# A change to a kernel

A Trainium2 kernel in raw Bass. Each change is traced through the code before it is run; then its result is given, and at the end why.

## The inputs

From the reference program:

~~~python
D_MODEL = 2048
BATCH = 1
SEQ = 512
DEPTH = 1
DEC_BATCH = 8
DEC_SEQ = 8
PAST_LEN = 4096
PAGE_SIZE = 128
N_META = 16
MIX_WIDTH = D_MODEL
GDN_HEAD_DIM = 128
GDN_HEADS = (MIX_WIDTH // 2) // GDN_HEAD_DIM
GDN_KEY_W = GDN_HEADS * GDN_HEAD_DIM
GDN_VAL_W = GDN_HEADS * GDN_HEAD_DIM
HG_HEAD_DIM = 128
HG_EXPAND = 128
HG_HEADS = (MIX_WIDTH - GDN_VAL_W) // HG_HEAD_DIM
HG_KEY_W = HG_HEADS * HG_EXPAND
HG_VAL_W = HG_HEADS * HG_HEAD_DIM
CONV_W = 4
CHUNK = 64
D_FF = 4 * D_MODEL
EPS = 1e-6
SPLIT_SIZES = (GDN_KEY_W, GDN_KEY_W, GDN_VAL_W, GDN_VAL_W, GDN_HEADS, GDN_HEADS,
               HG_KEY_W, HG_KEY_W, HG_VAL_W, HG_VAL_W)
N_IN = 2 * GDN_KEY_W + 2 * GDN_VAL_W + 2 * GDN_HEADS + 2 * HG_KEY_W + 2 * HG_VAL_W
kernel_name = "hymba_gdn_hgrn2_decoder_step"
_drawn_inputs = setup_inputs
def setup_inputs(seed: int = 0) -> dict:
    key = jax.random.key(seed)
    ks = jax.random.split(key, 20)
    f32 = jnp.float32
    nrm = lambda k, shape, s: jax.random.normal(k, shape, f32) * s
    dt = jnp.exp(jax.random.uniform(ks[9], (DEPTH, GDN_HEADS), f32)
                 * (math.log(0.1) - math.log(0.001)) + math.log(0.001))
    return {
        "x_prompt": nrm(ks[0], (BATCH, SEQ, D_MODEL), 1.0),
        "x_sample": nrm(ks[1], (DEC_BATCH, DEC_SEQ, D_MODEL), 1.0),
        "state_gdn_conv": nrm(ks[2], (DEPTH, DEC_BATCH, CONV_W - 1, 3 * GDN_KEY_W), 1.0),
        "state_gdn": nrm(ks[3], (DEPTH, DEC_BATCH, GDN_HEADS, GDN_HEAD_DIM, GDN_HEAD_DIM), 0.1),
        "state_hgrn": nrm(ks[4], (DEPTH, DEC_BATCH, HG_HEADS, HG_EXPAND, HG_HEAD_DIM), 0.5),
        "meta_tokens": nrm(ks[5], (N_META, D_MODEL), 1.0),
        "norm1_w": 1.0 + nrm(ks[6], (DEPTH, D_MODEL), 0.02),
        "w_in": nrm(ks[7], (DEPTH, D_MODEL, N_IN), D_MODEL ** -0.5),
        "conv_w": nrm(ks[8], (DEPTH, CONV_W, 3 * GDN_KEY_W), 0.5),
        "a_log": jnp.log(jax.random.uniform(ks[10], (DEPTH, GDN_HEADS), f32, 1.0, 16.0)),
        "dt_bias": dt + jnp.log(-jnp.expm1(-dt)),
        "gdn_norm_w": 1.0 + nrm(ks[11], (DEPTH, GDN_HEAD_DIM), 0.02),
        "hgrn_lb": nrm(ks[12], (DEPTH, HG_KEY_W), 0.1),
        "hgrn_norm_w": 1.0 + nrm(ks[13], (DEPTH, HG_HEAD_DIM), 0.02),
        "w_out": nrm(ks[14], (DEPTH, MIX_WIDTH, D_MODEL), MIX_WIDTH ** -0.5),
        "norm2_w": 1.0 + nrm(ks[15], (DEPTH, D_MODEL), 0.02),
        "w_up": nrm(ks[16], (DEPTH, D_MODEL, D_FF), D_MODEL ** -0.5),
        "w_down": nrm(ks[17], (DEPTH, D_FF, D_MODEL), D_FF ** -0.5),
        "final_norm_w": 1.0 + nrm(ks[18], (D_MODEL,), 0.02),
    }
def setup_inputs(seed=0):
    import zlib
    import numpy as np
    out = dict(_drawn_inputs(seed))
    spreads = {}
    factors = {'gdn_norm_w': 6.81, 'hgrn_norm_w': 6.804, 'norm2_w': 3.26, 'final_norm_w': 2.834}
    for name, (base, spread) in spreads.items():
        noise = np.random.default_rng([zlib.crc32(name.encode()), seed]).standard_normal(out[name].shape)
        drawn = base * np.exp(spread * noise) if base else spread * noise
        out[name] = __import__('jax').numpy.asarray(drawn.astype(out[name].dtype))
    for name, factor in factors.items():
        out[name] = (out[name] * factor).astype(out[name].dtype)
    return out
~~~

## The kernel

This version passes the check below. Parts that the changes do not touch are left out, as marked.

~~~python
from contextlib import ExitStack
import concourse.bass as bass
from concourse import mybir
F32 = mybir.dt.float32
F32R = mybir.dt.float32r
U8 = mybir.dt.uint8
ALU = mybir.AluOpType
ACT = mybir.ActivationFunctionType
AX = mybir.AxisListType
P = 128
D = 2048
KT = D // P
SB, ST = 8, 8
NS, NM, NP_ = SB * ST, 16, 512
T0 = NS + NM
N = T0 + NP_
HALF = N // 2
NW = 5
# ... lines 19 to 29 left out
UK = 8
# ... lines 31 to 33 left out
LEVELS = [1, 2, 4, 8, 16, 32, 64]
# ... lines 35 to 39 left out
CHUNKS = UP_PAIRS // KP
PAIRS = UP_PAIRS + CHUNKS * KP
BLOCKS = 6
IN_UNITS = 2 + 16 * HEADS
OUT_U0 = IN_UNITS
OUT_T0 = 1 + 8 * HEADS
MLP_U0 = OUT_U0 + 2 * KT
K_ORDER = list(range(KT))
MIX_GROUPS = [(0, 4), (4, 7), (8, 12), (12, 15)]
UB = [0, 1, 2, 4, 5, 6, 7]
BLOCK_AT = [2, 3, 0, 1, 4, 5]
LATE_SPLITS = {"l2": (8,), "l4": (9,), "l8": (10,), "l16": (11,), "l32": (12,), "l64": (13,), "o": (14,), "out": (15,)}
SPLITS_HI = {"gates": (7,), **LATE_SPLITS}
SPLITS_LO = {"gates_b": (7,), **LATE_SPLITS}
EARLY = 8
EARLY_HI = {"turn_v": 0, "diag": 1, "l2": 2, "l8": 3, "l32": 4, "l64": 5}
EARLY_LO = {"turn_k": 0, "diag": 1, "l2": 2, "l8": 3, "l32": 4, "l64": 5}
FILL_TO = {"gates": 7, "turn_v": 11, "turn_k": 16, "diag": 20, "l1": 24, "l2": 29, "l4": 34, "l8": 39, "l16": 45, "l32": 51,
           "l64": 56, "o": 60, "out": 64, "st0": 71}
OUT_STEPS = ([(0, k) for k in range(KP - 1)] + [(1, k) for k in range(4)] + [(0, KP - 1)] + [(1, k) for k in range(4, KP)]
             + [(q, k) for q in range(2, EARLY) for k in range(KP)]
             + [(q, k) for q in range(EARLY, 2 * EARLY) for k in range(KP, KT)]
             + [(q, k) for q in range(2 * EARLY, EARLY + KT) for k in range(KT)])
PART_AT = [(0, 288), (11520, 288), (576, 288), (1152, 288), (10592, 288), (12200, 288), (12776, 288), (11168, 2184)]
F_ORDER = ([f"{i}_{k}" for k in range(KP - 1) for i in range(3)]
           + ["0_7", "1_7", "3a", "3b", "2_7", "4", "5a", "5b", "6"])
VEC_ROWS = 3 * KT + HEADS + 2
def unit_of(p, i):
    return MLP_U0 + FORMS * p + i
def form_no(name):
    return F_ORDER.index(name) + 1
def ev_no(p, n):
    return 6 * p + n if p < UP_PAIRS else 6 * UP_PAIRS + FORMS * (p - UP_PAIRS) + n
def ev_end(p):
    return ev_no(p, 6 if p < UP_PAIRS else FORMS)
def last_unit(q):
    return q if q < 2 * EARLY else 2 * (q - EARLY) + 1
def unit_order(h, i):
    return {13: 14, 14: 13}.get(i, i) if h == HEADS - 1 else i
def out_done(q):
    return OUT_U0 + last_unit(q) + 1
STEPS = PAIRS - UP_PAIRS
FIRST_FORMS = len(F_ORDER) + FORMS
def window(p):
    return [(p - UP_PAIRS + i) % UP_PAIRS for i in range(KP)]
def block_loads(n):
    p = n // 4
    return 2 if p >= UP_PAIRS and p - UP_PAIRS + KP > UP_PAIRS else 1
def block_count(n):
    return 16 * sum(block_loads(m) for m in range(n % BLOCKS, n + 1, BLOCKS))
def step_forms(t, group):
    return FIRST_FORMS + 2 * (t - 1) + 1 + group
def w0(c):
    return 0 if c == 0 else T0 + P * (c - 1)
def wn(c):
    return T0 if c == 0 else P
MASK_STEPS = 5 + 2 + 4 + 5 + 4 + 1 + len(LEVELS) * (3 + NW) + NW
def settle(eng, spare, steps, name, h):
    i = steps.names.index(name)
    if i or not isinstance(h, int) or h:
        eng.wait_ge(steps.sem, h * steps.n + i)
    steps.done(eng.tensor_tensor(spare[:, 0:1], spare[:, 1:2], spare[:, 1:2], ALU.add), name)
class Steps:
    def __init__(self, sem, names):
        self.sem, self.names, self.n = sem, list(names), len(names)
        self.next = 0
        assert len(set(self.names)) == self.n
    def done(self, ins, name):
        assert self.names[self.next % self.n] == name, (self.names[self.next % self.n], name)
        self.next += 1
        ins.then_inc(self.sem, 1)
    def wait(self, eng, name, h):
        eng.wait_ge(self.sem, h * self.n + (self.names.index(name) + 1))
def spread(stages, first, last):
    n = len(stages)
    return {s: first + (i * (last - first)) // max(n - 1, 1) for i, s in enumerate(stages)}
INV = [b for b in LEVELS if b > 1]
T_STEPS = [f"{s}{b}" for b in INV[:-1] for s in ("p", "tp", "t")]
GDN_STAGES = {"gates": 0, "conv_out": 4, "norms": 15, "rows": 16, "scores": 20, "turn_v": 21, "turn_k": 22, "ws0": 23,
              "turn_r0": 24,
# ... lines 120 to 127 stand in the diff
             "one_lb", "dt", "clamp", "abs", "soft", "g", "b", "e_arg", "cols"]
GDN_PE = (["conv_in", "conv_out", "norms", "scores", "turn_v", "turn_k", "ws0", "turn_r0", "t1"] + T_STEPS
          + ["p64", "tp64", "vn0", "o0", "st0"] + [f"{s}_{c}" for c in range(1, NW) for s in ("ws", "vn", "st", "o")]
          + ["stb", "out"])
GDN_ACT = (["exp", "ln", "sig", "conv_out", "zexp", "zln", "zsig", "decay", "square", "eb", "rln", "rexp", "vt", "r0", "t1"] + [f"{s}{b}" for b in INV[:-1] for s in ("p", "t")] + ["p64", "vn0"]
           + [f"{s}_{c}" for c in range(1, NW) for s in ("vn", "o")] + ["osq", "oln", "oexp"])
GDN_DVE = (["conv_in", "conv_0", "conv_1", "conv_2", "last", "diff", "clamp", "zclamp", "qkv", "zs", "dm", "vb", "kn",
            "kb", "qn", "keb", "qe", "at", "qkd", "tt0", "tt1", "kd", "o0s", "r0"] + ["t2", "t4", "t8", "sb_scale", "t16", "t32"]
# ... lines 136 to 148 stand in the diff
    with ctx:
        def sb(name, shape, dt=F32, stack=ctx):
            return stack.enter_context(nc.sbuf_tensor(name, shape, dt))
        def sem(name):
            return ctx.enter_context(nc.semaphore(name))
        xT_dram = nc.dram_tensor("xT_scratch", [D, N], F32, kind="Internal").ap().rearrange("(k p) n -> p k n", p=P)
        mix_dram = nc.dram_tensor("mix_scratch", [D, N], F32, kind="Internal").ap().rearrange("(k p) n -> p k n", p=P)
        rows_dram = nc.dram_tensor("rows_scratch", [2, HEADS, N], F32, kind="Internal").ap()
        u_dram = nc.dram_tensor("u_forms", [UP_PAIRS, FORMS + 1, P, TH], F32, kind="Internal").ap()
        x1_dram = nc.dram_tensor("x1_scratch", [KP, P, 4, TH], F32, kind="Internal").ap()
        with ExitStack() as s:
            y = sb("y", [P, NW, D], stack=s)
        with ExitStack() as s:
            forms_b = sb("forms_b", [P, 4, 2, KP, TH], F32R, stack=s)
        h_hi = sb("h_hi", [P, KT, N], F32R)
        h_lo = sb("h_lo", [P, KT, N], F32R)
        w_raw = sb("w_raw", [P, RAW, UK, P])
        w_hi = sb("w_hi", [P, 2, UK, P], F32R)
        w_lo = sb("w_lo", [P, 2, UK, P], F32R)
        ident = sb("ident", [P, P])
        ones = sb("ones", [P, P])
        vecs = sb("vecs_t", [P, VEC_ROWS])
        norm2_w, lb_raw = vecs[:, KT:2 * KT], vecs[:, 2 * KT:2 * KT + HEADS]
        gdn_w, hg_w = (vecs[:, 2 * KT + HEADS + i:2 * KT + HEADS + i + 1] for i in range(2))
        final_w = vecs[:, 2 * KT + HEADS + 2:VEC_ROWS]
        eps = sb("eps", [P, 1])
        pool_spare, dve_spare = sb("pool_spare", [1, 4]), sb("dve_spare", [1, 2])
        rstd = sb("rstd", [P, N])
        with ExitStack() as s:
            x_tok = sb("x_tok", [P, NW, D], stack=s)
            xT = sb("xT", [P, KT, N], stack=s)
            conv_rows = sb("conv_rows", [TAPS * 3 * HEADS, P], stack=s)
            vec_rows = sb("vec_rows", [VEC_ROWS, P], stack=s)
            ssq = sb("ssq", [P, NW, 4], stack=s)
            ssum = sb("ssum", [P, NW], stack=s)
        diag = x_tok[:, 0, 0:NW * P].rearrange("p (a b) -> p a b", a=NW)
        with ExitStack() as s:
            part_mem = sb("part_mem", [P, 15536], stack=s)
        with ExitStack() as s:
            tmp = sb("tmp", [P, 12200], stack=s)
            u = sb("u", [P, 3, UW], stack=s)
            gz = sb("gz", [P, N], stack=s)
            hq, hf, hv, hz, ho = (sb(n, [P, N], stack=s) for n in ("hq", "hf", "hv", "hz", "ho"))
            last = sb("last", [P, (SB + 1) * PRE, 3], stack=s)
            hist_out = sb("hist_out", [3 * (SB + 1) * PRE, P], stack=s)
            state = sb("state", [P, SB, P], stack=s)
            hstate = sb("hstate", [P, SB, P], stack=s)
            beta_rows = sb("beta_rows", [16, N], stack=s)
            b_rows = sb("b_rows", [16, N], stack=s)
            b_col = sb("b_col", [P, NW, 16], stack=s)
            e_col = sb("e_col", [P, NW, 16], stack=s)
            lb = sb("lb", [P, HEADS], stack=s)
            one_lb = sb("one_lb", [P, HEADS], stack=s)
            lb_tmp = sb("lb_tmp", [P, 2, HEADS], stack=s)
            conv_w = sb("conv_w_t", [P, TAPS, 3, HEADS], stack=s)
            hist_in = sb("hist_in", [3 * SB * PRE, P], stack=s)
            masks = sb("masks", [P, len(LEVELS), P], stack=s)
            pmask = sb("pmask", [P, len(LEVELS), NW * 64], U8, stack=s)
            imask = sb("imask", [P, NW, P], U8, stack=s)
            causal = sb("causal", [P, NW, P], stack=s)
            seq_rows = sb("seq_rows", [P, SB + 1], stack=s)
            run = sb("run", [P, N], stack=s)
            dt_bias = sb("dt_bias_c", [16, 1], stack=s)
            a_exp = sb("a_exp", [16, 1], stack=s)
        top = [0]
        def at(*shape):
            n = 1
            for d in shape:
                n *= d
            v = tmp[:, top[0]:top[0] + n]
            top[0] += n
            assert top[0] <= 12200
            return v if len(shape) == 1 else v.rearrange("p (a b) -> p a b", a=shape[0])
        conv = at(3, CW)
        gate = at(3, CW)
        qkv = at(3, N)
        rs = at(2, N)
        aT, qkd, xl, tm, tT = (at(NW, P) for _ in range(5))
        pc = at(NW, 64)
        vbt = at(4, P)
        kdt = at(NW, P)
# ... lines 230 to 235 left out
        eb, qe = (conv_f[:, i * N:i * N + N] for i in range(1, 3))
        qe_keb = tmp[:, 2 * N:2 * N + 2 * 3 * CW].rearrange("p (a n) -> p a n", a=2)
        kb, vb, keb = (gate_f[:, i * N:i * N + N] for i in range(3))
        vx = gate_f[:, 0:(SB + 1) * P].rearrange("p (a b) -> p a b", a=SB + 1)
        beta_row, b_row = (t.rearrange("p a b -> p (a b)")[:, 0:N] for t in (kdt, tT))
# ... lines 241 to 290 left out
        mx = ctx.enter_context(nc.psum_tensor("mx", [P, 4, 512], F32))
# ... lines 292 to 369 left out
        hpe, hact, hdve = (Steps(sem("hg_pe"), HG_PE), Steps(sem("hg_act"), HG_ACT), Steps(sem("hg_dve"), HG_DVE))
# ... lines 371 to 373 left out
        dset = Steps(sem("dve_settled"), ["diag"] + [f"l{b}" for b in LEVELS])
# ... lines 375 to 384 left out
        def _(sp):
# ... lines 386 to 400 left out
            def head(h):
                for i in range(16):
                    j = unit_order(h, i)
                    col = (0 if j < 8 else HG0) + (j % 8) // 2 * GK
                    k0 = UK * (j % 2)
                    src = (w_in[:, k0:k0 + UK, col + h * P:col + h * P + P] if isinstance(h, int)
                           else w_in[:, k0:k0 + UK, bass.ds(h * P + col, P)])
# ... lines 408 to 411 left out
            def out_load(v):
                m, k0 = (v % EARLY, UK * (v // EARLY)) if v < 2 * EARLY else (v // 2, UK * (v % 2))
                load(w_out[:, k0:k0 + UK, m * P:m * P + P], OUT_U0 + v, (OUT_U0 + v) % RAW)
# ... lines 415 to 419 left out
            def mix_load(i):
                k0, k1 = MIX_GROUPS[i]
                sp.dma_start(raw[:, k0:k1, 0:NS], mix_dram[:, k0:k1, 0:NS]).then_inc(s_mixin[i], 16)
                sp.dma_start(raw[:, k0:k1, NS:TN], mix_dram[:, k0:k1, T0:N]).then_inc(s_mixin[i], 16)
# ... lines 424 to 455 left out
            for i, (k0, k1) in enumerate(((4, 5), (5, KP))):
                for j in range(2):
                    rows = slice(2 * k0 + j, 2 * k1 + j - 1, 2)
                    sp.dma_start(x1_half(j, 0)[:, k0:k1, 0:NS], xT_dram[:, rows, 0:NS]).then_inc(s_xT[i], 16)
                    sp.dma_start(x1_half(j, 0)[:, k0:k1, NS:TH], xT_dram[:, rows, T0:NM + TH]).then_inc(s_xT[i], 16)
                    sp.dma_start(x1_half(j, 1)[:, k0:k1, :], xT_dram[:, rows, NM + TH:N]).then_inc(s_xT[i], 16)
# ... lines 462 to 525 left out
        def _(pool):
# ... lines 527 to 577 left out
            for i, b in enumerate(LEVELS):
# ... lines 579 to 604 left out
            def hist_load(h):
                gpe.wait(pool, "conv_in", h)
# ... lines 607 to 619 left out
            def gdn_side(h, first):
# ... lines 621 to 625 left out
                for b in INV:
# ... lines 627 to 631 left out
                    i = LEVELS.index(b)
# ... lines 633 to 637 left out
                gdve.wait(pool, f"sc_{NW - 1}", h)
# ... lines 639 to 645 left out
            def hg_side(h):
# ... lines 647 to 652 left out
                hdve.wait(pool, f"sc_{NW - 1}", h)
                settle(pool, pool_spare[:, 2:4], hset, "sc", h)
                pool.dma_start(state1_of("hgrn_prompt", h), hsc[:, NW - 1, :]).then_inc(s_hsc_out, 16)
                hdve.wait(pool, "y", h)
# ... lines 657 to 659 left out
                hdve.wait(pool, "sb", h)
# ... lines 661 to 728 left out
        def bank(i, a, n, rows=P):
# ... lines 730 to 737 left out
        def _(pe):
# ... lines 739 to 787 left out
            cdve.wait(pe, "diag", 0)
            cdve.wait(pe, "x15", 0)
            mm(bank(0, 0, T0), ones[:, :], diag[:, 0, 0:T0], start=True, stop=True)
            for c in range(1, NW):
                ins = mm(bank(0, w0(c), P) if c < 4 else bank(1, 0, P), ones[:, :], diag[:, c, :], start=True, stop=True)
# ... lines 793 to 812 left out
            def gdn(stage, h, first):
                W = lambda steps, name: steps.wait(pe, name, h)
                if stage == "gates":
                    pass
                elif stage == "conv_out":
                    W(gdve, "last")
                    if not first:
                        hdve.wait(pe, "sb", h - 1)
                    gpe.done(pe.transpose(bank(0, 0, P, 3 * (SB + 1) * PRE), last[:, :, :].rearrange("p q j -> p (q j)"),
                                          ident[:, :]), "conv_out")
                elif stage == "norms":
                    W(gact, "square")
                    W(gact, "conv_out")
                    if not first:
                        hact.wait(pe, "oln", h - 1)
# ... lines 828 to 838 left out
                elif stage == "turn_v":
                    W(gdve, "at")
                    gpe.done(turns(0, lambda c: win(vb, c), range(1, NW)), "turn_v")
                elif stage == "turn_k":
                    W(gdve, "qkd")
                    gpe.done(turns(2, lambda c: win(qkv[:, 1, :], c), range(NW)), "turn_k")
                elif stage == "ws0":
                    W(gdve, "qe")
# ... lines 847 to 855 left out
                elif stage == "t1":
                    W(gdve, "kd")
                    W(gdve, "tt1")
                    gpe.done(turns(2, lambda c: tT[:, c, :], range(NW)), "t1")
                elif stage[0] == "p" and stage != "p64":
                    b = int(stage[1:])
                    gpool.wait(pe, f"x{b}", h)
                    if b == 2:
                        W(gact, "t1")
                        W(gact, "vt")
# ... lines 866 to 872 left out
                elif stage[:2] == "tp" and stage != "tp64":
                    b = int(stage[2:])
                    W(gact, f"p{b}")
                    W(gact, "t1" if b == 2 else f"t{b // 2}")
                    W(gact, "r0")
                    for c in t_levels(b):
                        ins = mm(bank(1, 64 * c, 64), tT[:, c, :], pc[:, c, :], start=True, stop=True)
                    gpe.done(ins, stage)
                elif stage[0] == "t" and stage[1:].isdigit():
                    b = int(stage[1:])
                    W(gdve, f"t{b}")
                    if b > 2:
                        W(gact, f"t{b // 2}")
                    gpe.done(turns(2, lambda c: tm[:, c, :], t_levels(b)), stage)
                elif stage == "p64":
                    gpool.wait(pe, "x64", h)
                    W(gdve, "t32")
                    W(gact, "p32")
                    for c in range(1, NW):
                        ins = mm(bank(0, 64 * c, 64), xl[:, c, :], tm[:, c, 0:64], start=True, stop=True)
                    gpe.done(ins, "p64")
                elif stage == "tp64":
                    W(gact, "p64")
                    W(gact, "t32")
                    for c in range(1, NW):
                        ins = mm(bank(1, 64 * c, 64, 64), pc[:, c, :], tT[:, c, 64:P], start=True, stop=True)
                    gpe.done(ins, "tp64")
                elif stage == "vn0":
                    W(gact, "t32")
                    W(gdve, "tt64")
                    gpe.done(mm(bank(1, 384, P), tT[:, 0, :], r, start=True, stop=True), "vn0")
                elif stage == "st0":
                    W(gact, "vn0")
                    gpe.done(mm(bank(3, 0, T0), vn, qkd[:, 0, 0:T0], start=True, stop=True), "o0")
                    W(gdve, "vx0")
                    gpe.done(mm(bank(2, 0, P), kdt[:, 0, :], vx[:, SB, :], start=True, stop=True), "st0")
                elif stage == "stb":
                    W(gdve, "vx")
                    W(gdve, "sc_4")
                    W(gact, "vn_4")
                    for i in range(2):
                        ins = mm(bank(i, 0, 512), kdt[:, 0, :], vx[:, 4 * i:4 * i + 4, :], start=True, stop=True)
                    gpe.done(ins, "stb")
                elif stage[:2] == "ws":
                    c = int(stage[3:])
                    W(gdve, f"sc_{c - 1}")
                    gpe.done(mm(bank(0, P * (c - 1), P), win(keb, c), sc[:, (c - 1) % 2, :], start=True, stop=True), stage)
                elif stage[:2] == "vn":
                    c = int(stage[3:])
                    W(gdve, f"r_{c}")
                    gpe.done(mm(bank(1, P * (c - 1), P), tT[:, c, :], r, start=True, stop=True), stage)
                elif stage[:3] == "st_":
                    c = int(stage[3:])
                    W(gact, f"vn_{c}")
                    gpe.done(mm(bank(2, P * (c - 1), P), kdt[:, c, :], vn, start=True, stop=True), stage)
                    if c == 1:
                        W(gdve, "o0")
                    mm(bank(3, P * (c - 1), P), sc[:, (c - 1) % 2, :], win(qe, c), start=True, stop=False)
                    gpe.done(mm(bank(3, P * (c - 1), P), vn, qkd[:, c, :], start=False, stop=True), f"o_{c}")
                else:
                    assert stage == "out"
                    W(gact, "osq")
                    W(gdve, "sb")
                    gpe.done(token_sums(0, rs[:, 0, :]), "out")
            def hg(stage, h, next_first):
                W = lambda steps, name: steps.wait(pe, name, h)
                if stage == "conv_in":
                    if next_first is not None:
                        conv_in(next_first, False)
                elif stage in ("gates", "gates_b"):
                    pass
                elif stage == "turn_v":
                    gact.wait(pe, "oln", h)
                    hpe.done(turns(0, lambda c: win(hv, c), range(NW)), "turn_v")
                elif stage == "turn_k":
                    W(hdve, "kd")
                    if next_first is not None:
                        gdve.wait(pe, "conv_in", next_first)
                    hpe.done(turns(2, lambda c: win(hkd, c), range(NW)), "turn_k")
                elif stage == "stw":
# ... lines 953 to 958 stand in the diff
                    hpe.done(ins, "stw")
                elif stage == "diag":
                    for c in range(NW):
                        ins = mm(mxf[:, 1024 + P * c:1024 + P * c + P], win(hk, c), win(hq, c), start=True, stop=True)
                    hpe.done(ins, "diag")
                elif stage[0] == "l":
# ... lines 965 to 978 stand in the diff
                        mm(bank(2, ST * b, ST), hstate[:, b, :], hqe[:, ST * b:ST * b + ST], start=b == 0,
                           stop=False, skip_group_check=True)
                    ins = mm(bank(2, 0, T0), hvt[:, 0, :], ha[:, 0, 0:T0], start=False, stop=True, skip_group_check=True)
                    hpe.done(ins, "o0")
                    for c in range(1, NW):
                        mm(bank(3, P * (c - 1), P), hvt[:, c, :], ha[:, c, :], start=True, stop=False)
                        ins = mm(bank(3, P * (c - 1), P), hsc[:, c - 1, :], win(hqe, c), start=False, stop=True)
                    hpe.done(ins, "o")
                elif stage == "st0":
                    for i in range(2):
                        ins = mm(bank(i, 0, 512), hkdt[:, 0, :], hvx[:, 4 * i:4 * i + 4, :], start=True, stop=True)
                    hpe.done(ins, "st0")
                else:
                    assert stage == "out"
                    W(hact, "osq")
                    hpe.done(token_sums(2, h_arg), "out")
            def conv_in(h, first):
                pe.wait_ge(s_hist, h * 16 + 16)
                if not first:
                    gdve.wait(pe, "sc_4", h - 1)
                n_ = 3 * SB * PRE
                gpe.done(pe.transpose(bank(2, 0, n_), hist_in[:, :], ident[0:n_, 0:n_]), "conv_in")
            def mixer_at(stages, run_stage, j):
                def after(k):
                    for st, pos in stages.items():
                        if pos == UK * j + k:
                            run_stage(st)
                return after
            def head(h, first):
                for j in range(16):
                    if j < 8:
                        def run_stage(st):
                            if not first:
                                hg(st, h - 1, h)
                            elif st == "conv_in":
                                conv_in(0, True)
                            elif st == "l1":
                                small_cols()
                        after = mixer_at(HG_STAGES, run_stage, j)
                    else:
                        after = mixer_at(GDN_STAGES, lambda st: gdn(st, h, first), j - 8)
                    t = unit_order(h, j)
                    unit(h * 16 + (2 + j), j % 2, 1 + t // 2, h * 8 + (1 + t // 2), UK * (t % 2), t % 2 == 0, t % 2 == 1,
                         after=after)
            head(0, True)
            for h in range(1, HEADS):
                head(h, False)
            def out_step(q, v, k, first, last_, unit_end):
                if q in (0, EARLY):
                    pe.wait_ge(s_k_lo, KT + K_ORDER.index(k) + 1)
                u_ = OUT_U0 + v
                ins = ktile(outs(q), u_ % 2, k % UK, k, first, last_, TH)
                if unit_end:
                    ins.then_inc(s_unit, 1)
            def out_tile(q, k):
                v = q if q < 2 * EARLY else 2 * (q - EARLY) + k // UK
                if k % UK == 0:
                    pe.wait_ge(s_lo, OUT_U0 + v + 1)
                k0, k1 = (0, KP) if q < EARLY else (KP, KT) if q < 2 * EARLY else (0, KT)
                if k == k0:
                    pe.wait_ge(s_evac, OUT_T0 + q - 1)
                out_step(q, v, k, k == k0, k == k1 - 1, k % UK == UK - 1)
            early = iter(OUT_STEPS)
            filled = 0
            for st in HG_STAGES:
                hg(st, HEADS - 1, None)
                while filled < FILL_TO.get(st, 0):
                    out_tile(*next(early))
                    filled += 1
            for q, k in early:
                out_tile(q, k)
            def part_product(p, i, ks):
                f_hi, f_lo = form(i)
                u_ = unit_of(p, i)
                out = pbank(p, "abacaba"[i])
                t = p - UP_PAIRS
                for k in ks:
                    if t > 0 and k == KP - 1 and i in (0, 3):
                        pe.wait_ge(s_flo, step_forms(t, i // 3))
                    if p == 0 and i < 3:
# ... lines 1059 to 1133 left out
        def _(act):
# ... lines 1135 to 1174 left out
            def small():
# ... lines 1176 to 1182 left out
                cdve.wait(act, "clamp", 0)
# ... lines 1184 to 1192 left out
            def gdn(stage, h, first):
                W = lambda steps, name: steps.wait(act, name, h)
                done = gact.done
                if stage == "gates":
                    W(gdve, "conv_2")
                    if not first:
                        hdve.wait(act, "y", h - 1)
                    done(A(gate, conv, ACT.Exp, scale=-1.0), "exp")
                    W(gdve, "clamp")
# ... lines 1202 to 1210 left out
                    W(gdve, "zclamp")
# ... lines 1212 to 1225 left out
                elif stage == "turn_v":
                    W(gpe, "turn_v")
                    done(A(vbt, wins(0, 4), ACT.Copy), "vt")
# ... lines 1229 to 1252 left out
                elif stage[:3] == "st_":
# ... lines 1254 to 1256 left out
                    if c == NW - 1:
                        W(gact, f"o_{c}")
                        W(gdve, "o0")
# ... lines 1260 to 1268 left out
            def decays(b, h):
                hdve.wait(act, f"arg{b}", h)
                v = level(h_arg, b)[:, :, 1, :] if b == 1 else h_arg[:, (0 if b < 8 else NS if b == 8 else T0):N]
                hact.done(A(v, v, ACT.Exp), f"e{b}")
            def hg(stage, h):
                W = lambda steps, name: steps.wait(act, name, h)
                done = hact.done
                if stage == "gates":
# ... lines 1277 to 1281 left out
                    W(hdve, "clamp")
                    done(A(hl, hf[:, :], ACT.Ln, bias=1.0), "ln")
                    done(A(hkd, hf[:, :], ACT.Ln, bias=1.0, scale=pick(lb, h)), "lnlb")
                    W(hact, "ln")
                    done(A(heb, hl, ACT.Exp, scale=-1.0), "sig")
                    W(hdve, "zclamp")
                    done(A(ho[:, :], ho[:, :], ACT.Ln, bias=1.0), "zln")
                    W(hact, "zln")
                    done(A(ho[:, :], ho[:, :], ACT.Exp, scale=-1.0), "zsig")
                elif stage == "gates_b":
                    W(hdve, "b")
                    W(hdve, "k")
                    done(A(heb, hb, ACT.Exp), "eb")
                    W(hdve, "kdarg")
                    done(A(hkd, hkd, ACT.Exp), "kdexp")
                elif stage == "turn_v":
                    W(hpe, "turn_v")
                    done(A(hvt, wins(0), ACT.Copy), "vt")
                    decays(1, h)
                elif stage == "turn_k":
                    decays(2, h)
                elif stage[0] == "l":
                    b = int(stage[1:])
                    if 1 < b < LEVELS[-1]:
                        decays(2 * b, h)
                elif stage == "o":
                    W(hpe, "o0")
                    done(A(ho[:, 0:T0], bank(2, 0, T0), ACT.Copy), "o0")
# ... lines 1310 to 1313 left out
                    W(hact, "o")
                    done(A(h_arg, ho[:, :], ACT.Square), "osq")
                elif stage == "out":
                    W(hpe, "out")
                    done(A(halves(hl), sums(2), ACT.Ln, bias=eps[:, :], scale=1.0 / P), "oln")
                    W(hact, "oln")
                    done(A(hl, hl, ACT.Exp, scale=-0.5), "oexp")
            def split_hi(n):
                k = K_ORDER[n]
                if k in (7, 15):
                    src = go if k == 7 else ho
                    (gdve if k == 7 else hdve).wait(act, "y", HEADS - 1)
                    A(h_hi[:, k, 0:NS], src[:, 0:NS], ACT.Copy)
                    A(h_hi[:, k, NS:TN], src[:, T0:N], ACT.Copy).then_inc(s_k_hi, 1)
                else:
                    g = [i for i, (k0, k1) in enumerate(MIX_GROUPS) if k0 <= k < k1][0]
                    act.wait_ge(s_mixin[g], 32)
                    A(h_hi[:, k, 0:TN], h_lo[:, k, 0:TN].bitcast(F32), ACT.Copy).then_inc(s_k_hi, 1)
            def head(h, first):
                for j in range(16):
                    hi_at(h, 16, 3 + j)
                    if j < 8:
                        for st, pos in HG_STAGES.items():
# ... lines 1337 to 1354 left out
            for st in HG_STAGES:
# ... lines 1356 to 1552 left out
        def _(dve):
# ... lines 1554 to 1585 left out
            cdve.done(TT(diag[:, :, :], ident[:, :].unsqueeze(1).to_broadcast([P, NW, P]),
                         ssum[:, :].unsqueeze(2).to_broadcast([P, NW, P]), ALU.mult), "diag")
# ... lines 1588 to 1612 left out
            def small_rest():
                cact.wait(dve, "b_exp", 0)
                cdve.done(TS(bag1, bag1, BIG, None, ALU.min), "clamp")
# ... lines 1616 to 1639 left out
            def convolve(j, h):
                o = conv[:, j, :]
                for t in range(TAPS):
# ... lines 1643 to 1647 left out
                    if t == 0:
                        dve.wait_ge(s_evac, h * 8 + (2 + j))
                        gdve.wait(dve, "conv_in", h)
# ... lines 1651 to 1658 left out
            def gdn(stage, h, first):
                W = lambda steps, name: steps.wait(dve, name, h)
                done = gdve.done
                if stage == "gates":
# ... lines 1663 to 1670 left out
                    done(TS(gate, gate, BIG, None, ALU.min), "clamp")
                    W(gact, "zexp")
                    done(TS(gze, gze, BIG, None, ALU.min), "zclamp")
# ... lines 1674 to 1679 left out
                    done(TT(gz[:, :], gz[:, :], gze, ALU.mult), "zs")
# ... lines 1681 to 1690 left out
                elif stage == "rows":
# ... lines 1692 to 1695 left out
                    done(TT(qe, qkv[:, 0, :], eb, ALU.mult), "qe")
# ... lines 1697 to 1705 left out
                elif stage == "turn_k":
                    W(gpe, "turn_k")
                    e = e_col[:, :, h + HEADS:h + HEADS + 1] if isinstance(h, int) else e_col[:, :, bass.ds(h + HEADS, 1)]
                    done(TT(kdt, wins(2), e.to_broadcast([P, NW, P]), ALU.mult), "kd")
# ... lines 1710 to 1714 left out
                elif stage[:2] == "tp" and stage != "tp64":
# ... lines 1716 to 1721 left out
                    if b == 8:
                        W(gpe, "ws0")
                        last_ = seq(eb)[:, :, ST - 1:ST].to_broadcast([P, SB, P])
                        done(TT(state[:, :, :], state[:, :, :], last_, ALU.mult), "sb_scale")
# ... lines 1726 to 1729 left out
                elif stage == "vn0":
                    W(gact, "vn0")
                    W(gpe, "scores")
                    done(TS(vx[:, SB, :], vn, seq_rows[:, SB:SB + 1], None, ALU.mult), "vx0")
                    done(TT(vx[:, 0:SB, :], vn.unsqueeze(1).to_broadcast([P, SB, P]),
                            seq_rows[:, 0:SB].unsqueeze(2).to_broadcast([P, SB, P]), ALU.mult), "vx")
                elif stage == "st0":
                    W(gpe, "st0")
                    if not first:
                        dve.wait_ge(s_gsc_out, h * 16)
                    done(dve.tensor_copy(sc[:, 0, :], bank(2, 0, P)), "sc_0")
                    dve.tensor_copy(go[:, NS:T0], bank(3, NS, NM))
                    done(TT(go[:, 0:NS], go[:, 0:NS], bank(3, 0, NS), ALU.add), "o0")
                elif stage == "stb":
                    W(gpe, "stb")
                    W(gdve, "sb_scale")
# ... lines 1746 to 1750 left out
                elif stage[:3] == "st_":
                    c = int(stage[3:])
                    W(gpe, f"o_{c}")
                    W(gdve, f"sc_{c - 1}")
                    end = w0(c) + P - 1
                    done(STT(sc[:, c % 2, :], sc[:, (c - 1) % 2, :], eb[:, end:end + 1], bank(2, P * (c - 1), P),
                             ALU.mult, ALU.add), f"sc_{c}")
                elif stage == "out":
                    W(gact, "oexp")
                    done(STT(go, go, gdn_w, rs[:, 1, :], ALU.mult, ALU.mult), "y1")
                    W(gdve, "y1")
                    W(gdve, "zs")
                    done(TT(go, go, gz[:, :], ALU.mult), "y")
            def level_arg(i, h):
                b = LEVELS[i]
                if i:
                    hdve.wait(dve, "q1" if i == 1 else f"kk{LEVELS[i - 1]}", h)
# ... lines 1768 to 1771 left out
                hdve.done(TT(o[:, :, 1, :], v[:, :, 1, :], ref, ALU.subtract), f"arg{b}")
            def level_ops(i, h):
                b = LEVELS[i]
                o = level(h_arg, b)
                hact.wait(dve, f"e{b}", h)
                if i:
                    hpe.wait(dve, f"l{LEVELS[i - 1]}", h)
                hdve.done(TT(compact(hqq, b), level(hq, b)[:, :, 1, :], o[:, :, 1, :], ALU.mult), f"q{b}")
                if i:
                    hdve.done(TT(level(hkk, b)[:, :, 0, :], level(hk, b)[:, :, 0, :], o[:, :, 0, :], ALU.mult), f"kk{b}")
                if i + 1 < len(LEVELS):
                    level_arg(i + 1, h)
            def take_level(i, h):
                b = LEVELS[i]
                W = lambda steps, name: steps.wait(dve, name, h)
                W(hpe, f"l{b}")
                W(hdve, f"a{LEVELS[i - 1]}" if i else "diag")
                settle(dve, dve_spare, dset, f"l{b}", h)
                if b == 64:
                    hdve.done(dve.tensor_copy(ha[0:64, 1:, 64:P], wins(i % 2, NW, 64)[0:64, 1:, :]), "a64")
# ... lines 1792 to 1800 left out
                hdve.done(dve.copy_predicated(right, msk, dat), f"a{b}")
            def hg(stage, h, nxt):
                W = lambda steps, name: steps.wait(dve, name, h)
                done = hdve.done
                if stage == "conv_in":
                    if nxt is not None:
                        history(nxt)
                elif stage == "gates":
                    W(hact, "exp")
                    done(TS(hf[:, :], hf[:, :], BIG, None, ALU.min), "clamp")
                    W(hact, "zexp")
                    done(TS(ho[:, :], ho[:, :], BIG, None, ALU.min), "zclamp")
                    W(hact, "lnlb")
                    W(hact, "sig")
                    done(TT(hl, hkd, hl, ALU.subtract), "g")
                    W(hdve, "g")
                    done(scan(hb, hl), "b")
                    done(TS(hk, hf[:, :], pick(one_lb, h), None, ALU.mult), "k0")
                    W(hdve, "k0")
                    done(TT(hk, hk, heb, ALU.mult), "k")
                elif stage == "gates_b":
                    W(hdve, "b")
                    done(end_arg(hkd, hb), "kdarg")
                    W(hact, "kdexp")
                    W(hdve, "k")
                    done(TT(hkd, hkd, hk, ALU.mult), "kd")
                    level_arg(0, h)
                elif stage == "turn_v":
                    W(hact, "vt")
# ... lines 1830 to 1833 left out
                    done(TT(hvx, hvt[:, 0:1, :].to_broadcast([P, SB + 1, P]),
                            seq_rows[:, :].unsqueeze(2).to_broadcast([P, SB + 1, P]), ALU.mult), "vx")
                elif stage == "turn_k":
                    W(hpe, "turn_k")
                    done(dve.tensor_copy(hkdt, wins(2)), "kdt")
                    level_ops(0, h)
                elif stage == "stw":
                    W(hpe, "stw")
                    done(dve.tensor_copy(hsc[:, 0, :], bank(0, 0, P)), "sc_0")
                    for c in range(1, NW):
                        W(hdve, f"sc_{c - 1}")
                        end = w0(c) + P - 1
                        done(STT(hsc[:, c, :], hsc[:, c - 1, :], heb[:, end:end + 1], mxf[:, P * c:P * c + P],
                                 ALU.mult, ALU.add), f"sc_{c}")
                elif stage == "diag":
                    W(hpe, "diag")
                    hpool.wait(dve, "zero", h)
                    settle(dve, dve_spare, dset, "diag", h)
                    done(dve.copy_predicated(ha, imask[:, :, :], wins(2)), "diag")
                    W(hact, "eb")
                    done(TT(hqe, hq[:, :], heb, ALU.mult), "qe")
                    W(hact, "zsig")
                    done(TT(hz[:, :], hz[:, :], ho[:, :], ALU.mult), "zs")
                elif stage[0] == "l":
                    i = LEVELS.index(int(stage[1:]))
# ... lines 1859 to 1861 left out
                    if i == len(LEVELS) - 1:
                        take_level(i, h)
                elif stage == "st0":
                    W(hpe, "o")
                    last_ = seq(heb)[:, :, ST - 1:ST]
                    done(TT(hstate[:, :, :], hstate[:, :, :], last_.to_broadcast([P, SB, P]), ALU.mult), "sb_scale")
                    W(hpe, "st0")
                    W(hdve, "sb_scale")
                    done(TT(hstate[:, :, :], hstate[:, :, :], wins(0, SB), ALU.add), "sb")
                elif stage == "out":
                    W(hact, "oexp")
                    done(STT(ho[:, :], ho[:, :], hg_w, hl, ALU.mult, ALU.mult), "y1")
                    W(hdve, "y1")
                    W(hdve, "zs")
                    done(TT(ho[:, :], ho[:, :], hz[:, :], ALU.mult), "y")
            def history(h):
                gpe.wait(dve, "conv_in", h)
                gdve.done(dve.tensor_copy(u[:, :, 0:UP0].rearrange("p j (b t) -> p j b t", b=SB)[:, :, :, 0:PRE],
                                          bank(2, 0, 3 * SB * PRE).rearrange("p (b q j) -> p j b q", b=SB, j=3)), "conv_in")
# ... lines 1881 to 1898 left out
            def head(h, first):
                for j in range(16):
# ... lines 1901 to 1910 left out
                    if j < 8:
                        for st, pos in HG_STAGES.items():
                            if pos // UK == j:
# ... lines 1914 to 1917 left out
                                elif st == "conv_in":
# ... lines 1919 to 1966 left out
            for st in HG_STAGES:
# ... lines 1968 to 2212 left out
~~~

## The check

Each version is built for the chip and then run in the instruction-level simulator with its race detector on. The run must end, and the outputs must be finite and agree with the reference within bounds. A version can fail by a data race, a semaphore race, a deadlock, NaN or inf, wrong values, a read of memory that it has not written, or a refusal by the build. The simulator fills memory that was never written with NaN and refuses most reads of bytes that still belong to an earlier tile. The race detector takes semaphore waits and drains, with what follows from them, as order. Queue order serves between TensorE's matmuls and transposes, except in the row-tile case below; on another engine it does not order a compute instruction's write after an earlier compute instruction's read, whatever the distance. It also counts as data races, when nothing orders them, two engines on one PSUM bank and 32-partition quadrant, reads included; two matmuls from different row tiles of one tiling mode into one bank and quadrant; and two Pool instructions in which different Q7 cores both read or both write the same 16 partitions, the cores being counted from each operand's start partition. A wait on an engine's compute instruction covers its earlier compute instructions. Most reads of SBUF or PSUM bytes last written under another tensor's name are refused, padding included.

## Change 1, to the kernel above

~~~diff
--- before.py
+++ after.py
@@ -120,8 +120,8 @@
               **spread(["t1"] + T_STEPS + ["p64", "tp64", "vn0", "st0"]
                        + [f"{s}_{c}" for c in range(1, NW) for s in ("ws", "vn", "st")], 25, 57),
               "stb": 58, "out": 61}
-HG_STAGES = {"gates": 0, "conv_in": 5, "gates_b": 8, "turn_v": 10, "turn_k": 18, "stw": 20, "diag": 22,
-             **spread([f"l{b}" for b in LEVELS] + ["o", "out", "st0"], 24, 58)}
+HG_STAGES = {"gates": 0, "conv_in": 5, "gates_b": 8, "turn_v": 10, "turn_k": 18, "diag": 20,
+             **spread([f"l{b}" for b in LEVELS] + ["stw", "o", "out", "st0"], 22, 58)}
 START_PE = ["conv_rows", "vec_rows"] + [f"turn{k}" for k in range(KT)] + ["rstd", "cols"]
 START_ACT = ["ln", "exp", "a", "lb", "b_exp", "b_ln", "b_sig", "s_exp", "s_ln", "e_exp"]
 START_DVE = ["params", "ssq0"] + [f"x{k}" for k in range(KT)] + ["ssum", "diag", "rstd", "lb0", "lb1", "lb2", "lb3",
@@ -136,13 +136,12 @@
            + ["tt64", "vx0", "vx", "sc_0", "o0"] + [f"{s}_{c}" for c in range(1, NW) for s in ("r", "sc")]
            + ["sb", "y1", "y"])
 GDN_POOL = [f"x{b}" for b in INV]
-HG_PE = ["turn_v", "turn_k", "stw", "diag"] + [f"l{b}" for b in LEVELS] + ["o0", "o", "out", "st0"]
+HG_PE = ["turn_v", "turn_k", "diag"] + [f"l{b}" for b in LEVELS] + ["stw", "o0", "o", "out", "st0"]
 HG_ACT = (["exp", "zexp", "ln", "lnlb", "sig", "zln", "zsig", "eb", "kdexp", "vt"] + [f"e{b}" for b in LEVELS]
           + ["o0", "o", "osq", "oln", "oexp"])
 LEVEL_DVE = [s for i, b in enumerate(LEVELS[1:]) for s in ([f"a{LEVELS[i]}", f"q{b}", f"kk{b}"] + ([f"arg{2 * b}"] if b < 64 else []))]
-HG_DVE = (["clamp", "zclamp", "g", "b", "k0", "k", "kdarg", "kd", "arg1", "vx", "kdt", "q1", "arg2", "sc_0"]
-          + [f"sc_{c}" for c in range(1, NW)] + ["diag", "qe", "zs"] + LEVEL_DVE + ["a64"]
-          + ["y1", "y", "sb_scale", "sb"])
+HG_DVE = (["clamp", "zclamp", "g", "b", "k0", "k", "kdarg", "kd", "arg1", "vx", "kdt", "q1", "arg2", "diag", "qe", "zs"]
+          + LEVEL_DVE + ["a64"] + [f"sc_{c}" for c in range(NW)] + ["y1", "y", "sb_scale", "sb"])
 HG_POOL = ["zero"]
 def hymba_kernel(nc, io):
     ctx = ExitStack()
@@ -953,6 +952,7 @@
                     W(hdve, "kdt")
                     W(hdve, "vx")
                     W(hact, "vt")
+                    W(hdve, "a64")
                     mm(bank(0, 0, P), hkdt[:, 0, :], hvx[:, SB, :], start=True, stop=True)
                     for c in range(1, NW):
                         ins = mm(mxf[:, P * c:P * c + P], hkdt[:, c, :], hvt[:, c, :], start=True, stop=True)
@@ -965,14 +965,17 @@
                     b = int(stage[1:])
                     i = LEVELS.index(b)
                     W(hdve, f"kk{b}" if i else "q1")
-                    W(hdve, "sc_4" if i < 2 else f"a{LEVELS[i - 2]}")
+                    if i < 2:
+                        W(hact, "vt")
+                    else:
+                        W(hdve, f"a{LEVELS[i - 2]}")
                     n_ = 64 if b == 64 else P
                     for c in t_levels(b):
                         left = win(hkk if i else hk, c, n_)
                         ins = mm(bank(i % 2, 64 * c, 64, n_), left, hqq[:, ctok(c):ctok(c) + 64], start=True, stop=True)
                     hpe.done(ins, stage)
                 elif stage == "o":
-                    W(hdve, "a64")
+                    W(hdve, "sc_4")
                     W(hact, "eb")
                     pe.wait_ge(s_hst, h * 16 + 16)
                     for b in range(SB):
~~~

### Trace

1. The diff, in order.
 - HG_STAGES: "stw" leaves position 20. "diag" moves from 22 to 20, and the spread is now l1..l64, stw, o, out, st0 over 22..58.
 - HG_PE: "stw" goes from after "turn_k" to after "l64" (semaphore hg_pe).
 - HG_DVE: "sc_0".."sc_4" go from before "diag" to after "a64" (semaphore hg_dve).
 - PE stage "stw": gains `W(hdve, "a64")`. It writes mx bank 0 and columns 512..639, in bank 1.
 - PE stages "l1" and "l2": wait for hact "vt" instead of hdve "sc_4". They use banks 0 and 1.
 - PE stage "o": waits for "sc_4" instead of "a64". It uses banks 2 and 3.

2. Positions. The spread has n = 11, first 22, last 58, so position = 22 + i*36//10: l1 22, l2 25, l4 29, l8 32, l16 36, l32 40, l64 43, stw 47, o 50, out 54, st0 58. All lie below 64, so every stage falls in units j = 0..7. The dict order is gates, conv_in, gates_b, turn_v, turn_k, diag, l1..l64, stw, o, out, st0, the same as position order. `FILL_TO.get(st, 0)` has no "stw" key and returns 0, which closes the lookup.

3. Do the asserts in `Steps.done` hold? PE signals turn_v, turn_k, diag, l1..l64, stw, o0, o, out, st0, which matches HG_PE. DVE signals vx, then kdt, q1, arg2, then diag, qe, zs, then the levels with a64 taken in the l64 stage, then sc_0..sc_4 in stw, y1, y in out, and sb_scale, sb in st0. The new HG_DVE lists exactly that. Lines 1859 to 1861 of the level stage are left out, but LEVEL_DVE itself is unchanged. `[f"sc_{c}" for c in range(NW)]` gives five names. No build assert shows here.

4. Bank 0 and 1 users on PE: turn_v (`turns(0, ..., range(NW))`, 640 columns), l1 (bank 0), l2 (bank 1), ... l64 (bank 0), stw, st0. ACT reads turn_v's output in `done(A(hvt, wins(0), ACT.Copy), "vt")`. Could l1 overwrite bank 0 while ACT still reads? `W(hact, "vt")` at l1 and l2 closes it. DVE's "sc" reads no longer lie between, so dropping "sc_4" there is sound.

5. Could stw overwrite l64 in bank 0 or l32 in bank 1 before DVE has taken them? "a64" reads `wins(i % 2, NW, 64)` with i = 6, bank 0, and "a32" is an earlier DVE step that reads bank 1. The added `W(hdve, "a64")` covers both.

6. Could st0 write banks 0 and 1 while DVE still reads stw's output? PE stage "o" comes first with `W(hdve, "sc_4")`, the last of those reads. That same wait, placed after a64 in HG_DVE, also covers ha, which "o" reads, and the hsc slices. Closed.

7. Banks 2 and 3 on PE: turn_k (`turns(2, lambda c: win(hkd, c), range(NW))`, flat columns 1024..1663), then diag (`mxf[:, 1024 + P * c:1024 + P * c + P]` for c = 0..4, the same 640 columns). The reader of turn_k's output is DVE: `W(hpe, "turn_k")` then `done(dve.tensor_copy(hkdt, wins(2)), "kdt")`. What makes the diag matmuls wait for that copy?

8. Before the change PE ran turn_k, stw, diag, and stw opens with `W(hdve, "kdt")`. That wait preceded diag on the PE queue and ordered it. The wait stayed inside stw, which now runs at 47, while diag runs at 20. The diag branch is:
 `for c in range(NW): ins = mm(mxf[:, 1024 + P * c:...], win(hk, c), win(hq, c), start=True, stop=True)` followed by `hpe.done(ins, "diag")`.
 It has no wait at all.

9. Does something between the two stages order it? In `mixer_at`, turn_k at 18 runs after k = 2 of unit j = 2 and diag at 20 after k = 4 of the same unit. Only the k-tiles 3 and 4 of one weight unit lie between. The bodies of `unit` and `ktile` are left out. A weight unit's operands were already in use from k = 0 of that unit, and no printed wait between the stages names "kdt". turn_k's own waits are hdve "kd" and gdve "conv_in", both before the kdt copy. A wait met before or at turn_k cannot cover a DVE read that itself needs `W(hpe, "turn_k")`. The first later wait that covers kdt is `W(hdve, "q1")` in l1 at 22, after diag.

10. Trip h = 1, running hg for head 0: PE finishes turn_k and raises hg_pe. DVE must then see it and copy 640 columns per partition out of banks 2 and 3. Meanwhile PE issues two k-tiles and writes columns 1024..1663. The write has no order against the read. Middle and last heads in the loop repeat this. In the closing loop over HG_STAGES, out tiles 11..15 lie between turn_k and diag. Their printed waits are on s_k_lo, s_lo and s_evac, none tied to kdt by a printed line, but the earlier heads already decide.

11. The Trainium skill's PSUM page says two engines on one bank and 32-partition quadrant at the same time collide, a TensorE write against a VectorE read included, and asks for a semaphore guard by bank and quadrant. Here both use the same bytes as well, so it is also a plain write after read. If PE is early, hkdt would receive diag products in place of k, which would spoil the states too, but the unordered pair is met first.

12. Other new orders. The operands of diag are safe: hk is finished by "k", which precedes the "kd" that turn_k waits on. DVE's diag read is followed by PE's "o" writes to banks 2 and 3 only after sc_4, a later DVE step. Pool's hsc store still waits on `sc_4` and settles. Lines 1830 to 1833, which may hold the hsc reuse wait, are left out. No cycle shows: DVE sc_0 needs PE stw, stw needs a64, and a64 needs l64, all forward in order.

13. Weighing: names, positions and banks 0 and 1 are consistent. The one fault is that moving stw took the `kdt` wait away from in front of diag, leaving PE's write of banks 2 and 3 unordered with DVE's kdt read from the first hg pass. The forecast is a data race on PSUM.

Verdict before the run: it fails with a data race (chance of passing: 4 in 100).

### Result

The version failed with a data race.

~~~text
PsumBankConflict: PSUM bank conflict (core 0): DVE READ(mx) and the earlier PE WRITE(mx) both use PSUM bank 6, partitions 0-31, and nothing orders them: the earlier instruction is PE instruction #1245 and engine DVE is only synchronized with PE instructions through #1229.
Prior Instruction I-3441 :  PE Matmult out=[dt.float32@mx_set+1408:[[2048, 128], [1, 128]]] in=[dt.float32@hq_set+336:[[592, 128], [1, 128]], dt.float32@tmp_set+3368:[[12200, 128], [1, 128]]] start_tensor_calc=True stop_tensor_calc=True tile_size=(128, 128) tile_position=(0, 0) 
Current Instruction I-28881 : DVE TensorCopy wait:S[hg_pe]>=2 out=[dt.float32@tmp_set+8672:[[12200, 128], [1, 640]]] in=[dt.float32@mx_set+1024:[[2048, 128], [1, 640]]]  update:S[hg_dve]++1
~~~

## Trying a fix

Steps 7 to 10 found this fault. PE #1245 is the c = 3 diag product (`mx` column 1024 + 384 = 1408, bank 6). DVE's `kdt` copy starts at `hg_pe` >= 2, which covers PE only through #1229. The `diag` branch needs the `kdt` wait that left with `stw`.

~~~diff
--- before.py
+++ after.py
@@ -959,4 +959,5 @@
                     hpe.done(ins, "stw")
                 elif stage == "diag":
+                    W(hdve, "kdt")
                     for c in range(NW):
                         ins = mm(mxf[:, 1024 + P * c:1024 + P * c + P], win(hk, c), win(hq, c), start=True, stop=True)
~~~

The wait puts all five diag products after DVE has read `wins(2)`, in every head and in the closing loop. `kdt` needs only `turn_k`, `vx` and earlier steps, and PE waited for it at position 20 before the change too, so no new cycle is seen. No count or position changes. The remaining risk is an alias of `hsc` or `hqe` in left-out lines that the late `stw` exposes; that is small, since both were already live across the levels. Chance of passing: 90 in 100.

The patched version passed the check.

The pass confirms that `W(hdve, "kdt")` in "diag" supplies the missing order, in the simulator; the patched version was not run on a chip. The patch cures the fault and keeps "stw" behind the levels. It takes away the overlap of the diag products with DVE's copy, which was the hazard itself. The forecast's alias risk for `hsc` and `hqe` was a guess at left-out lines; the check found no such fault.

## Why change 1 failed

The rule is that a TensorE write into a PSUM bank and quadrant has to wait for another engine's earlier read there. It comes from the check and from the skill's PSUM page. Before the change, `W(hdve, "kdt")` at the head of "stw" protected "diag" through PE's queue order. By that page a chip can be harmed too: an overlap raises an error and spoils the read, and an early write would replace the transposes (not run).

The trace in hindsight. The forecast was right. Steps 8 and 9 decided it, and they hold. One detail of step 10 is false and does not touch the verdict: of out tiles 11..15, which are (0, 7) and (1, 4) to (1, 7), only (0, 7) meets a printed wait, on s_k_lo; the s_lo and s_evac waits of `out_tile` stand at k = 0. The positions 22 to 58 and the column range 1024..1663 recount correctly. Step 9 leaned on the left-out bodies of `unit` and `ktile`; the failing run's message settles that doubt, since nothing ordered the read and the write. Step 12 left the reuse of hsc open because lines are left out; the patched version keeps that arrangement and passes the check. Its pass also supports the closures on banks 0 and 1 in steps 4 to 6, for the simulator only.

To carry over. When a stage with waits is moved later in an engine's queue, list each wait it carried and check every stage it used to precede, above all one that writes a PSUM bank and quadrant whose reader that wait covered, at the same columns or not.
